# A change to a kernel

A Trainium2 kernel in Tile. Each change is traced through the code before it is run; then its result is given, and at the end why.

## The inputs

From the reference program:

~~~python
D_MODEL = 1024
BATCH = 1
SEQ = 2048
DEPTH = 1
CHUNK = 64
SUB_CHUNK = 16
N_SUB = CHUNK // SUB_CHUNK
N_MEM = 256
M_HEADS = 4
M_DK = 128
M_DV = 128
M_QK = M_HEADS * M_DK
M_WIDTH = M_HEADS * M_DV
CONV_W = 4
G_HEADS = 4
G_DK = 64
G_DV = 128
G_QK = G_HEADS * G_DK
G_WIDTH = G_HEADS * G_DV
G_RANK = 16
G_TAU = 16.0
MIX_WIDTH = M_WIDTH + G_WIDTH
X_HEADS = 4
X_DH = D_MODEL // X_HEADS
D_FF = 4 * D_MODEL
ALPHA = (2.0 * DEPTH) ** 0.25
BETA = (8.0 * DEPTH) ** -0.25
LN_EPS = 1e-5
IN_SIZES = (M_QK, M_QK, M_WIDTH, M_WIDTH, M_HEADS, M_HEADS, G_QK, G_QK, G_WIDTH, G_WIDTH, G_RANK)
IN_COLS = sum(IN_SIZES)
IN_SPLITS = tuple(int(s) for s in np.cumsum(IN_SIZES)[:-1])
kernel_name = "hymba_mlstm_gla_deepnorm_memxattn"
_first_inputs = setup_inputs
_narrow_inputs = setup_inputs
~~~

The reference program's inputs, by name, type and shape:

~~~text
x: float32 [1, 2048, 1024]
mem: float32 [1, 256, 1024]
ln_in_g: float32 [1024]
ln_in_b: float32 [1024]
w_in: float32 [1, 1024, 3608]
conv_w: float32 [1, 4, 1024]
conv_b: float32 [1, 1024]
m_i_bias: float32 [1, 4]
m_f_bias: float32 [1, 4]
m_norm_g: float32 [1, 512]
g_lr_w: float32 [1, 16, 256]
g_lr_b: float32 [1, 256]
g_norm_g: float32 [1, 512]
w_out: float32 [1, 1024, 1024]
ln1_g: float32 [1, 1024]
ln1_b: float32 [1, 1024]
x_wq: float32 [1, 1024, 1024]
x_wk: float32 [1, 1024, 1024]
x_wv: float32 [1, 1024, 1024]
x_wo: float32 [1, 1024, 1024]
ln2_g: float32 [1, 1024]
ln2_b: float32 [1, 1024]
w_ff1: float32 [1, 1024, 4096]
w_ff2: float32 [1, 4096, 1024]
ln3_g: float32 [1, 1024]
ln3_b: float32 [1, 1024]
~~~

## The kernel

This version passes the check below. Parts that the changes do not touch are left out, as marked.

~~~python
from contextlib import ExitStack
import numpy as np
import concourse.bass as bass
from concourse import bass_isa, mybir
from concourse._compat import with_exitstack
from concourse.masks import make_identity
F32 = mybir.dt.float32
F16 = mybir.dt.float16
I32 = mybir.dt.int32
U8 = mybir.dt.uint8
AF = mybir.ActivationFunctionType
ALU = mybir.AluOpType
AX = mybir.AxisListType
P = 128
T = 2048
D = 1024
KC = D // P
NT = T // P
TB = 512
# ... lines 20 to 51 left out
def layer_kernel(ctx: ExitStack, tc, a, out):
# ... lines 53 to 55 left out
    sm = ctx.enter_context(tc.tile_pool(name="sm", bufs=3))
    wst = ctx.enter_context(tc.tile_pool(name="wst", bufs=1))
# ... lines 58 to 73 left out
    h0_d = [dram.tile([P, D], F32, name=f"h0_d{i}") for i in range(NT)]
    ah2_d = [dram.tile([P, D], F32, name=f"ah2_d{i}") for i in range(NT)]
    y_d = [dram.tile([CPB, P, 8, 2, P], F16, name=f"y_d{b}") for b in range(NB)]
    h2_d = [dram.tile([P, 7, D], F16, name=f"h2_d{i}") for i in range(NT // 2)]
    w1_d = [dram.tile([4, P, 2048], F16, name=f"w1_d{j}") for j in range(NJ)]
    w2_d = [dram.tile([2, P, 2048], F16, name=f"w2_d{j}") for j in range(NJ)]
# ... lines 80 to 82 left out
    wqk_d = [dram.tile([2, P, 2048], F16, name=f"wqk_d{h}") for h in range(4)]
    vo_d = [dram.tile([2, P, 2048], F16, name=f"vo_d{h}") for h in range(4)]
    def pow2(mx, name, k=1, bufs=4, pool=None, bits=14):
        pool = pool or sm
        e = sm.tile([P, k], I32, name="p2e")
        n = sm.tile([P, k], I32, name="p2n")
        s = pool.tile([P, k], I32, name=f"{name}_s", bufs=bufs)
        v = pool.tile([P, k], I32, name=f"{name}_i", bufs=bufs)
        nc.vector.tensor_scalar(e, mx.bitcast(I32), EXP_FIELD, None, ALU.bitwise_and)
        nc.vector.tensor_scalar(n, e, float(64 << 23), -1.0, ALU.max, ALU.mult)
        nc.vector.tensor_scalar(s, n, float((254 + bits) << 23), None, ALU.add)
        nc.vector.tensor_scalar(v, e, float(64 << 23), float(bits << 23), ALU.max, ALU.subtract)
        return s.bitcast(F32), v.bitcast(F32)
# ... lines 96 to 107 left out
    def all_max(mx):
        r = sm.tile([P, 1], F32, name="amx")
        nc.gpsimd.partition_all_reduce(r, mx, P, bass_isa.ReduceOp.absmax)
        return r
# ... lines 112 to 118 left out
    def split_with(stg, s, hi, lo, pool=False):
        if pool:
            nc.scalar.activation(stg, stg, AF.Copy, scale=s)
            nc.scalar.copy(hi, stg)
            nc.gpsimd.tensor_tensor(lo, stg, hi, ALU.subtract)
        else:
            nc.scalar.activation(hi, stg, AF.Copy, scale=s)
            nc.vector.scalar_tensor_tensor(lo, stg, s, hi, ALU.mult, ALU.subtract)
    def w_pair(pool=None):
        pool = pool or wsp
        return pool.tile([P, 2048], F16, name="whi"), pool.tile([P, 2048], F16, name="wlo")
    def prep(src, inv_other=None, pool=False, stg=None, pair=None):
        stg = load_stage(src, stg)
        mx = sm.tile([P, 1], F32, name="wmx")
        hi, lo = pair or w_pair()
        absmax(mx, stg)
        s, v = pow2(all_max(mx), "w", bufs=10)
        split_with(stg, s, hi, lo, pool)
# ... lines 137 to 140 left out
        return hi, lo, v
# ... lines 142 to 147 left out
    def gb_load(pool, g, b, name):
        gt = pool.tile([P, D], F32, name=f"g_{name}")
        bt = pool.tile([P, D], F32, name=f"b_{name}")
# ... lines 151 to 153 left out
    def ln_scale(gt, bt, name, bits=14):
# ... lines 155 to 159 left out
        s, inv = pow2(bd, name, bufs=1, pool=const, bits=bits)
        nc.scalar.activation(gt, gt, AF.Copy, scale=s)
        nc.scalar.activation(bt, bt, AF.Copy, scale=s)
# ... lines 163 to 165 left out
    def layer_norm(x, gt, bt, spread=False):
        st = sm.tile([P, 2, 6], F32, name="st")
        mv = sm.tile([P, 2], F32, name="mv")
        rs = sm.tile([P, 2], F32, name="rs")
        for i in range(2):
            nc.vector.bn_stats(st[:, i, :], x[:, i * 512:(i + 1) * 512])
        nc.vector.bn_aggr(mv, st.rearrange("p a b -> p (a b)"))
        nc.vector.tensor_scalar(rs[:, 0:1], mv[:, 1:2], EPS, None, ALU.add)
        nc.gpsimd.tensor_tensor(rs[:, 1:2], rs[:, 0:1], mhalf[:, 0:1], ALU.pow)
        if spread:
            nm = sm.tile([P, 1], F32, name="amx")
            nc.vector.scalar_tensor_tensor(nm, mv[:, 0:1], -1.0, rs[:, 1:2], ALU.mult, ALU.mult)
            nc.scalar.activation(x, x, AF.Identity, scale=rs[:, 1:2], bias=nm)
# ... lines 179 to 181 left out
        nc.vector.scalar_tensor_tensor(x, x, mv[:, 0:1], gt, ALU.subtract, ALU.mult)
        nc.vector.scalar_tensor_tensor(x, x, rs[:, 1:2], bt, ALU.mult, ALU.add)
    def hilo(x, hs, scale):
        nc.scalar.activation(hs[:, 0], x, AF.Copy, scale=scale)
        nc.vector.scalar_tensor_tensor(hs[:, 1], x, scale, hs[:, 0], ALU.mult, ALU.subtract)
# ... lines 187 to 195 left out
    with ExitStack() as actx:
# ... lines 197 to 199 left out
        hT = [slab([P, CPB, 2, KC, P], F16) for b in range(2)]
        pxctx, p1ctx = ExitStack(), ExitStack()
        px = pxctx.enter_context(tc.tile_pool(name="px", bufs=1, reuse_waits="tile", side="right"))
        p1 = p1ctx.enter_context(tc.tile_pool(name="p1", bufs=1, reuse_waits="tile", side="right"))
        est = slab([P, 2, 2048], F32)
        ew = slab([P, 4, 2048], F16)
        gt, bt = gb_load(p1, a["ln_in_g"], a["ln_in_b"], "in")
        inv_h0, ai_h0 = ln_scale(gt, bt, "h0")
        def ln_in(i):
            x = p1.tile([P, D], F32, name="x", bufs=NX)
            nc.sync.dma_start(x, a["x"][i * P:(i + 1) * P, :])
            layer_norm(x, gt, bt)
            b, ii = divmod(i, CPB)
            hs = p1.tile([P, 2, D], F16, name="hs", bufs=NHS)
            hilo1(x, hs, nc.vector)
            to_T(hT[b][:, ii].rearrange("p s k t -> p (s k) t"), hs.rearrange("p s d -> p (s d)"))
# ... lines 216 to 218 left out
        wg_h = p1.tile([P, KC, 48], F16, name="wg_h")
        wg_l = p1.tile([P, KC, 48], F16, name="wg_l")
        gmx = sm.tile([P, 1], F32, name="wmx")
        absmax(gmx, wg)
        s_wg, v_wg = pow2(all_max(gmx), "wg", bufs=1, pool=const)
# ... lines 224 to 240 left out
        s_ym, inv_ym = pow2(bm2, "ym", bufs=1, pool=const)
        def gates(b):
# ... lines 243 to 246 left out
            nc.scalar.activation(gs, pg[0:48, :], AF.Copy, scale=inv_g[0:48])
# ... lines 248 to 252 left out
        def inproj_fm(b, w, n0, dst, scale):
            pq = ps_mm()
            hi, lo = (t.rearrange("p (k n) -> p k n", k=KC) for t in w)
            mm3(pq, [(hi[:, k, n0:n0 + P], lo[:, k, n0:n0 + P], hT[b][:, :, 0, k, :], hT[b][:, :, 1, k, :])
                     for k in range(KC)])
            nc.scalar.activation(dst, pq, AF.Copy, scale=scale)
        def inproj_tm(b, w, cb):
            hi, lo = (t.rearrange("p (k n) -> p k n", k=KC) for t in w)
            for u in range(2):
                pv = ps_mm()
                for v in range(2):
                    i = u * 2 + v
                    mm3(pv[:, v * 256:(v + 1) * 256],
                        [(hT[b][:, i, 0, k, :], hT[b][:, i, 1, k, :], hi[:, k, :], lo[:, k, :]) for k in range(KC)])
# ... lines 267 to 273 left out
        def m_inproj(h, b, w):
            (qh, ql, qv), (vh, vl, vv) = w
            qk = []
            for j in range(2):
# ... lines 278 to 291 left out
                qk.append(cv)
# ... lines 293 to 295 left out
            def cb(u, pv):
                nc.scalar.activation(v1[:, u * 2:u * 2 + 2, 0:P], pv[:, :, 0:P], AF.Copy, scale=vv)
                nc.scalar.activation(sg[:, u * 2:u * 2 + 2, :], pv[:, :, P:2 * P], AF.Sigmoid, scale=vv)
# ... lines 299 to 302 left out
        def gate_math():
# ... lines 304 to 312 left out
            nc.scalar.activation(y, y, AF.Exp, scale=-1.0)
# ... lines 314 to 393 left out
        def m_rec(h, b, blk, u):
# ... lines 395 to 417 left out
            st = sm.tile([P, CPB, 6], F32, name="mst", bufs=2)
            mv = sm.tile([P, CPB, 2], F32, name="mmv")
            for c in range(CPB):
                nc.vector.bn_stats(st[:, c], num[:, c, 0:P])
                nc.vector.bn_aggr(mv[:, c], st[:, c])
# ... lines 423 to 426 left out
            t1 = sm.tile([P, CPB], F32, name="mt1")
            nc.vector.tensor_tensor(t1, r, r, ALU.mult)
            nc.vector.tensor_tensor(t1, t1, mv[:, :, 1], ALU.mult)
            nc.vector.tensor_scalar(t1, t1, EPS, None, ALU.add)
            t2 = sm.tile([P, CPB], F32, name="mt2")
            nc.gpsimd.tensor_tensor(t2, t1, mhalf[:, 0:CPB], ALU.pow)
            nc.vector.scalar_tensor_tensor(t2, t2, s_ym, r, ALU.mult, ALU.mult)
            y = rk[0].tile([P, CPB, P], F32, name="y", bufs=1)
            for c in range(CPB):
                nc.vector.tensor_scalar(y[:, c], num[:, c, 0:P], mv[:, c, 0:1], t2[:, c:c + 1], ALU.subtract, ALU.mult)
            nc.vector.tensor_tensor(y, y, sg, ALU.mult)
            y_out(h, b, y)
        def y_out(h, b, y):
            yh = rk[0].tile([P, CPB, 2, P], F16, name="yh")
# ... lines 441 to 470 left out
        def g_inproj(p, b, w):
# ... lines 472 to 482 left out
            def cbv(u, pv):
                for j in range(2):
                    nc.scalar.activation(vs[j][:, u * 2:u * 2 + 2, :], pv[:, :, j * P:(j + 1) * P], AF.Copy, scale=vv)
            def cbg(u, pv):
                for j in range(2):
                    nc.scalar.activation(zg[j][:, u * 2:u * 2 + 2, :], pv[:, :, j * P:(j + 1) * P], AF.Silu, scale=gv)
# ... lines 489 to 499 left out
            s_t, i_t = pow2(bd, "gy", k=CPB)
# ... lines 501 to 503 left out
        def g_gate(u):
# ... lines 505 to 510 left out
            t1 = p2.tile([P, TB], F32, name="t1")
            bc = p2.tile([P, TB], F32, name="bc", bufs=2)
            nc.vector.tensor_scalar(t1, pz, G["glb"][:, p:p + 1], 0.0, ALU.add, ALU.min)
            nc.scalar.activation(bc, pz, AF.Abs, bias=G["glb"][:, p:p + 1])
            nc.scalar.activation(bc, bc, AF.Exp, scale=-1.0)
            nc.scalar.activation(bc, bc, AF.Ln, bias=1.0)
            nc.gpsimd.tensor_tensor(t1, t1, bc, ALU.subtract)
            for c in range(CPB):
                cs = slice(c * P, (c + 1) * P)
                nc.vector.tensor_tensor_scan(bc[:, cs], G["one"], t1[:, cs], 0.0, ALU.mult, ALU.add)
            bcs[u] = bc
        def g_rec(p, b, blk, u):
# ... lines 523 to 526 left out
            for li_, m in enumerate(LEVELS):
# ... lines 528 to 536 left out
                nc.scalar.activation(x, x, AF.Exp, scale=0.0625)
                nc.vector.tensor_tensor(x4[:, :, 1], x4[:, :, 1], q4[:, :, 1], ALU.mult)
                nc.gpsimd.tensor_tensor(x4[:, :, 0], x4[:, :, 0], k4[:, :, 0], ALU.mult)
                xh = p2.tile([P, TB], F16, name="lxh", bufs=3)
                xl = p2.tile([P, TB], F16, name="lxl", bufs=3)
# ... lines 542 to 564 left out
            nc.scalar.activation(e0, bc, AF.Exp, scale=0.0625)
# ... lines 566 to 572 left out
            nc.scalar.activation(kg, kg, AF.Exp, scale=0.0625)
# ... lines 574 to 626 left out
        def x_mem():
# ... lines 628 to 630 left out
            s, v = pow2(all_max(mx), "mem", bufs=1, pool=const)
            hi = px.tile([P, 2048], F16, name="mem_h")
            lo = px.tile([P, 2048], F16, name="mem_l")
            split_with(stg, s, hi, lo)
            xm["v"] = (hi.rearrange("p (k n) -> p k n", k=KC), lo.rearrange("p (k n) -> p k n", k=KC), v)
# ... lines 636 to 648 left out
        def x_a(n):
            h, side = divmod(n, 2)
            mh, ml, mv = xm["v"]
# ... lines 652 to 658 left out
            nc.scalar.activation(kf, pk, AF.Copy, scale=w1[2])
            mx = sm.tile([P, 1], F32, name="kmx")
            absmax(mx, kf)
            s, v = pow2(all_max(mx), "kf")
            kh = px.tile([P, 2, 256], F16, name="kh")
            kl = px.tile([P, 2, 256], F16, name="kl")
# ... lines 665 to 668 left out
        def x_b(n):
# ... lines 670 to 673 left out
            if wo_:
                hi, lo = (wo_.tile([P, 2048], F16, name=f"xo{j}", bufs=1) for j in range(2))
            else:
                hi, lo = w_pair()
            for u in range(4):
# ... lines 679 to 690 left out
                nc.scalar.activation(hi[:, us], pw, AF.Copy, scale=float(2.0 ** -23))
                nc.vector.scalar_tensor_tensor(lo[:, us], pw, float(2.0 ** -23), hi[:, us], ALU.mult, ALU.subtract)
            dst = wqk_d[h] if side == 0 else vo_d[h]
            nc.sync.dma_start(dst[0], hi)
            nc.sync.dma_start(dst[1], lo)
        def b_out_weights(bw):
# ... lines 697 to 701 left out
            mx1 = sm.tile([P, 1], F32, name="wmx")
            nc.vector.tensor_tensor(mx1, mx[:, 0:1], mx[:, 1:2], ALU.max)
            s_wo, v_wo = pow2(all_max(mx1), "wo", bufs=1, pool=const)
            for i in (1, 0, 2, 3):
                if i != 1:
                    stg = load_stage(a["w_out"][i])
                hi = bw.tile([P, 2, D], F16, name=f"wo_h{i}")
                lo = bw.tile([P, 2, D], F16, name=f"wo_l{i}")
                s = s_wo
                if i >= 2:
                    mx1 = sm.tile([P, 1], F32, name="wmx")
                    absmax(mx1, stg)
                    s, v = pow2(all_max(mx1), f"wo{i}", bufs=1, pool=const)
                    nc.vector.tensor_scalar(inv_y[:, i - 2], inv_y[:, i - 2], v, None, ALU.mult)
                split_with(stg, s, hi.rearrange("p a b -> p (a b)"), lo.rearrange("p a b -> p (a b)"))
                wo[2 * i] = (hi[:, 0], lo[:, 0])
                wo[2 * i + 1] = (hi[:, 1], lo[:, 1])
# ... lines 719 to 723 left out
        def b_x_weights():
            out = []
            for src, k in ((wqk_d, KC), (vo_d, 2)):
                dst = []
                for h2 in range(2):
                    t = slab([P, 2, 2, k, 2048 // k], F16)
                    for hh in range(2):
                        for s_ in range(2):
                            nc.sync.dma_start(t[:, hh, s_], src[h2 * 2 + hh][s_].rearrange("p (k n) -> p k n", k=k))
                        dst.append([t[:, hh, 0], t[:, hh, 1]])
                out.append(dst)
            return out
        rs_, es_ = {}, {}
        def s1(i, pool):
            yt = wsp.tile([P, 8, 2, P], F16, name="whi")
            to_T(yt.rearrange("p f s t -> p (f s) t"), y_d[i // CPB][i % CPB].rearrange("p f s t -> p (f s t)"))
            r = rr.tile([P, D], F32, name="r") if i % 6 < 2 else pool.tile([P, D], F32, name="r", bufs=4)
            nc.gpsimd.dma_start(r, h0_d[i])
            nc.scalar.activation(r, r, AF.Copy, scale=ai_h0)
# ... lines 743 to 749 left out
            hs = wsp.tile([P, 2, D], F16, name="whi")
            hilo1(r, hs, nc.vector)
            h1T = wsp.tile([P, 2, KC * P], F16, name="wlo")
            to_T(h1T.rearrange("p s (k t) -> p (s k) t", t=P), hs.rearrange("p s d -> p (s d)"))
            nc.scalar.activation(r, r, AF.Copy, scale=ai_h1)
# ... lines 755 to 792 left out
        hT += [slab([P, CPB, 2, KC, P], F16) for b in (2, 3)]
# ... lines 794 to 811 left out
        for u in range(len(units)):
# ... lines 813 to 829 left out
            if nx < 8:
                x_a(nx)
                xa.append(nx)
# ... lines 833 to 835 left out
            if units[u] == ("g", 1, NB - 1):
                gla.close()
                rr = ctx.enter_context(tc.tile_pool(name="rr", bufs=2, reuse_waits="tile", side="right"))
                bw = b2ctx.enter_context(tc.tile_pool(name="bw", bufs=1, reuse_waits="tile", side="right"))
# ... lines 840 to 843 left out
    with ExitStack() as bctx:
# ... lines 845 to 857 left out
        def s2(i):
# ... lines 859 to 863 left out
            for u in range(2):
# ... lines 865 to 874 left out
                for v in range(2):
                    h = u * 2 + v
                    nc.scalar.activation(e[:, h], pp[:, v * 256:(v + 1) * 256], AF.Exp, scale=c4[:, h:h + 1],
# ... lines 878 to 881 left out
            hs = bx.tile([P, 2, D], F16, name="hs2")
            for h in range(4):
                hilo(e[:, h], hs[:, :, h * NMEM:(h + 1) * NMEM], r4[:, h:h + 1])
            pT = bx.tile([P, 2, KC * P], F16, name="pT")
            to_T(pT.rearrange("p s (k t) -> p (s k) t", t=P), hs.rearrange("p s d -> p (s d)"))
            es_[i] = pT
        def s3(i):
# ... lines 889 to 901 left out
            t1, t2, t3, t4 = (fm[:, k * 512:(k + 1) * 512] for k in range(4))
            a0, a1, c0, c1_ = r0[:, 0:512], r0[:, 512:D], r1[:, 0:512], r1[:, 512:D]
            nc.gpsimd.tensor_tensor(t1, c0, a0, ALU.subtract)
            nc.gpsimd.tensor_tensor(t3, c1_, c0, ALU.subtract)
            nc.vector.tensor_tensor(t2, c1_, t1, ALU.subtract)
            nc.vector.tensor_tensor(t4, a1, t2, ALU.subtract)
            for k, src in ((0, r0), (2, c1_), (3, fm[:, 0:D]), (5, fm[:, D:2 * D])):
                n = src.shape[-1] // 512
                hs = bx.tile([P, 2, 2, 512], F16, name="hs3", bufs=2)[:, 0:n]
# ... lines 911 to 914 left out
            for ii, rr in ((i - 1, r0), (i, r1)):
                nc.scalar.activation(rr, rr, AF.Copy, scale=ai_h2)
                nc.gpsimd.dma_start(ah2_d[ii], rr)
        even = [None]
        c1ctx = ExitStack()
        forms, acc = {}, [None] * NT
        ORDER = (0, 4, 5, 3, 1, 2, 6)
        def c_form(t, half, f):
            for p in range(4):
                to_T(t[:, p].rearrange("p s k t -> p (s k) t"), h2_d[half * 4 + p][:, f])
            forms[half, f] = t
        def form_tile(pool, name):
            return pool.tile([P, 4, 2, 4, P], F16, name=name)
        def form_stage(t):
            return t.bitcast(F16).rearrange("p (i s k t) -> p i s k t", i=4, s=2, k=4)
        wv = inv_y.rearrange("p a b -> p (a b)")
        w1t, w2t, stgs, us = {}, {}, [None, None], []
# ... lines 932 to 942 left out
        def w1_tasks(j, stg):
# ... lines 944 to 948 left out
            def bound():
                q["m"] = sm.tile([P, 1], F32, name="wmx")
                sq_bound(q["m"], stg, sh)
            def scale():
                q["s"], v = pow2r(all_max(q["m"]), "w", bufs=10, bits=12)
                nc.vector.tensor_tensor(wv[:, j:j + 1], v, inv_h2, ALU.mult)
            def split_a():
                split_with(stg[:, 0:D], q["s"], ah[:, 0:D], al[:, 0:D])
            def split_b():
                split_with(a22, q["s"], ah[:, D:D + 512], al[:, D:D + 512])
                for d, t in ((2, ah), (3, al)):
                    nc.sync.dma_start(w1_d[j][d][:, 0:1536], t[:, 0:1536])
            def sums_a():
                nc.gpsimd.tensor_tensor(a22, a21, a22, ALU.add)
                nc.gpsimd.tensor_tensor(a21, a11, a21, ALU.subtract)
            def sums_b():
                nc.gpsimd.tensor_tensor(a11, a22, a11, ALU.subtract)
                nc.gpsimd.tensor_tensor(a12, a12, a11, ALU.subtract)
            def split_s():
                nc.scalar.activation(sh, stg, AF.Copy, scale=q["s"])
            def split_l(n):
                ns = slice(n * D, (n + 1) * D)
                nc.vector.scalar_tensor_tensor(sl[:, ns], stg[:, ns], q["s"], sh[:, ns], ALU.mult, ALU.subtract)
                if n == 0:
                    return
                if j + 1 < NJ:
                    w1_load(j + 1)
                for d, t in ((0, sh), (1, sl)):
                    nc.sync.dma_start(w1_d[j][d], t)
            def last():
                split_with(stg, q["s"], sh, sl)
                for d, t in ((0, sh), (1, sl)):
                    nc.sync.dma_start(w1_d[j][d], t)
            return dict(bound=bound, scale=scale, split_a=split_a, split_b=split_b, sums_a=sums_a, sums_b=sums_b,
                        split_s=split_s, split_l=split_l, last=last)
        def w1_load(j):
            nc.sync.dma_start(stgs[0] if j == 0 else stgs[1], a["w_ff"][2 * j])
        def w2_load(j):
            nc.sync.dma_start(stgs[0], a["w_ff"][2 * j + 1])
        def w1_reload(j):
            w1_new(j)
            (sh, sl), (ah, al) = w1t[j]
            for d, t in enumerate((sh, sl, ah[:, 0:1536], al[:, 0:1536])):
                nc.sync.dma_start(t, w1_d[j][d][:, 0:t.shape[-1]])
        def w2_tasks(j):
            stg = stgs[0]
            hi, lo = w2t[j]
            q = {}
            def bound():
                q["m"] = sm.tile([P, 1], F32, name="wmx")
                sq_bound(q["m"], stg, hi)
            def scale():
                q["s"], v = pow2r(all_max(q["m"]), "w", bufs=10)
                nc.vector.tensor_copy(wv[:, NJ + j:NJ + j + 1], v)
            def split():
                split_with(stg, q["s"], hi, lo)
                if j + 1 < NJ:
                    w2_load(j + 1)
                for d, t in ((0, hi), (1, lo)):
                    nc.sync.dma_start(w2_d[j][d], t)
            return dict(bound=bound, scale=scale, split=split)
        def w2_reload(j):
            for d in range(2):
                nc.sync.dma_start(w2t[j][d], w2_d[j][d])
        def ffn1(j, half, extra):
            fs = w1_forms(j)
            def prod(wn, f, odd):
                wh, wl = fs[wn]
                t = forms[half, f]
                bank = ps_o() if odd else ps_mm()
                mm3(bank, [(wh[:, k], wl[:, k], t[:, :, 0, k, :], t[:, :, 1, k, :]) for k in range(4)])
                return bank
            def tasks(k):
                for t in extra.get(k, ()):
                    t()
            c11, u2, u3, c22 = zt
            mx = sm.tile([P, 4], F32, name="zmx")
            def relu2(k):
                nc.scalar.activation(zt[k], zt[k], AF.Relu)
                nc.scalar.activation(zt[k], zt[k], AF.Square, accum_out=mx[:, k:k + 1])
            nc.scalar.copy(c11, prod("A11", 0, 0))
            tasks(0)
            nc.vector.tensor_tensor(u2, prod("S2", 4, 1), c11, ALU.add)
            tasks(1)
            nc.vector.tensor_tensor(u3, prod("S3", 5, 0), u2, ALU.add)
            tasks(2)
            nc.scalar.copy(c22, prod("S1", 3, 1))
            nc.gpsimd.tensor_tensor(u2, u2, c22, ALU.add)
            nc.gpsimd.tensor_tensor(c22, c22, u3, ALU.add)
            tasks(3)
            nc.vector.tensor_tensor(c11, prod("A12", 1, 0), c11, ALU.add)
            relu2(0)
            relu2(3)
            tasks(4)
            nc.vector.tensor_tensor(u2, prod("S4", 2, 1), u2, ALU.add)
            relu2(1)
            tasks(5)
            nc.vector.tensor_tensor(u3, prod("A22", 6, 0), u3, ALU.add)
            relu2(2)
            tasks(6)
            return mx
        def u_tasks(j, mx, u):
            q = {}
# ... lines 1052 to 1064 stand in the diff
            if i == NT:
                b2ctx.close()
                c1 = c1ctx.enter_context(tc.tile_pool(name="c1", bufs=1, reuse_waits="tile", side="right"))
                for f in ORDER[:5]:
                    c_form(form_tile(c1, f"hf{f}"), 0, f)
            if i == 2:
                s2(0)
            if i - 1 < NT:
                s2(i - 1)
            if i == NT:
                za, zb = slab([P, 4096], F32), slab([P, 4096], F32)
                stgs[1] = za[:, 0:2048]
                zt += [za[:, 2048 + k * 512:2560 + k * 512] for k in range(4)]
                for n, f in enumerate(ORDER[5:]):
                    c_form(form_stage(zb[:, n * 2048:(n + 1) * 2048]), 0, f)
                w1_load(1)
            if i == NT + 1:
                mx_0 = ffn1(0, 0, {})
            s3(i - 2)
            if i == NT - 2:
                stgs[0] = wst.tile([P, 2048], F32, name="stg")
                w1_new(0)
                w1_load(0)
                t = w1_tasks(0, stgs[0])
                for k in ("bound", "scale", "split_a", "split_b", "sums_a", "sums_b"):
                    t[k]()
                t["last"]()
    with ExitStack() as cctx:
        cctx.enter_context(c1ctx)
        cc_ = cctx.enter_context(tc.tile_pool(name="cc", bufs=1, reuse_waits="tile"))
# ... lines 1095 to 1109 stand in the diff
            uh, ul, iv = uu
            w2h, w2l = (t.rearrange("p (k n) -> p k n", k=2) for t in w2)
            for n in range(2):
                ns = slice(n * 512, (n + 1) * 512)
                po = ps_s()
                mm3(po, [(uh[:, 2 * f + q, p * P:(p + 1) * P], ul[:, 2 * f + q, p * P:(p + 1) * P], w2h[:, f, ns],
                          w2l[:, f, ns]) for f in range(2)])
# ... lines 1117 to 1132 stand in the diff
                    nc.scalar.activation(x, x, AF.Identity, scale=rs[:, 1:2], bias=nm)
                    nc.gpsimd.tensor_tensor(x, x, g3, ALU.mult)
                    nc.gpsimd.tensor_tensor(x, x, b3_, ALU.add)
                else:
                    nc.vector.scalar_tensor_tensor(x, x, mv[:, 0:1], g3, ALU.subtract, ALU.mult)
                    nc.vector.scalar_tensor_tensor(x, x, rs[:, 1:2], b3_, ALU.mult, ALU.add)
                nc.sync.dma_start(out[ii * P:(ii + 1) * P, :], x)
            return stats, apply
        for ii in range(8):
            c_acc(ii)
        stgs[0] = wst.tile([P, 2048], F32, name="stg")
        w2_load(0)
# ... lines 1145 to 1151 stand in the diff
            t1["bound"]()
            t1["scale"]()
            t1["split_a"]()
            t1["split_b"]()
            t1["sums_a"]()
            t1["sums_b"]()
# ... lines 1158 to 1167 stand in the diff
            slots = None
            for half in range(2):
                for j in range(NJ):
                    if half == 0 and j == 0:
                        continue
                    n += 1
                    ex = {}
                    if half == 0:
                        w2t[j] = [w2s[n % 2][:, k] for k in range(2)]
                        t2 = w2_tasks(j)
                        if j + 1 < NJ:
                            w1_new(j + 1)
# ... lines 1180 to 1190 stand in the diff
                                ex[k - 1] = [lambda k=k: c_form(slots[k], 1, ORDER[k])]
# ... lines 1192 to 1209 stand in the diff
                    if half == 1 and j < NJ - 1 or half == 1:
                        w2_reload(j)
                    ut = u_tasks(j, mx, u)
                    if half == 1 and j >= NJ - 2:
                        for t in ut:
# ... lines 1215 to 1239 stand in the diff
                items = pend
                if k == 0:
                    for kk in (0, 1):
                        for p_ in pend[:2]:
                            ffn2_tile(8 + kk, *p_, kk)
                if k < 2:
                    items = pend[2:]
                for p_ in items:
                    ffn2_tile(8 + k, *p_, k)
                if ln:
                    ln()
                st_, ln = ln3(8 + k, k % 2 == 0)
                st_()
            ln()
def host_arrays(inp):
    def tk(w):
        k, n = w.shape
        return w.reshape(k // P, P, n).transpose(1, 0, 2).reshape(P, -1)
    x = inp["x"][0]
    w_in = inp["w_in"][0]
    mixb = []
    for h in range(4):
        c = slice(h * P, (h + 1) * P)
        mixb.append(tk(np.concatenate([w_in[:, 0:512][:, c], w_in[:, 512:1024][:, c]], 1)))
        mixb.append(tk(np.concatenate([w_in[:, 1024:1536][:, c], w_in[:, 1536:2048][:, c]], 1)))
    for p in range(2):
        c = slice(p * P, (p + 1) * P)
        c2 = slice(p * 256, (p + 1) * 256)
        mixb.append(tk(np.concatenate([w_in[:, 2056:2312][:, c], w_in[:, 2312:2568][:, c]], 1)))
        mixb.append(tk(w_in[:, 2568:3080][:, c2]))
        mixb.append(tk(w_in[:, 3080:3592][:, c2]))
    wgate = tk(np.concatenate([w_in[:, 2048:2056], np.zeros((D, 24), w_in.dtype), w_in[:, 3592:3608]], 1))
    wx = []
    for h in range(4):
        c = slice(h * 256, (h + 1) * 256)
        wx += [tk(inp["x_wk"][0][:, c]), tk(inp["x_wq"][0][:, c].T), tk(inp["x_wv"][0][:, c]), tk(inp["x_wo"][0][c, :])]
    wff = []
    for j in range(NJ):
        c = slice(j * FB, (j + 1) * FB)
        w1 = tk(inp["w_ff1"][0][:, c]).reshape(P, KC, 2, P).transpose(0, 2, 1, 3).reshape(P, -1)
        wff += [w1, tk(inp["w_ff2"][0][c, :])]
    conv = np.concatenate([inp["conv_w"][0], inp["conv_b"]], 0)
    conv = conv.T.reshape(8, P, 5).transpose(1, 0, 2).reshape(P, 40)
    cneg = np.where(np.arange(P)[:, None] <= np.arange(P)[None, :], 0.0, -1e30).astype(np.float32)
    arr = dict(
        x=x, memT=tk(inp["mem"][0].T), w_mix=np.stack(mixb), w_gate=wgate,
        gate_b=np.stack([np.repeat(inp["m_i_bias"][0], 16), np.repeat(inp["m_f_bias"][0], 16)], 1),
        conv=conv, m_norm_g=inp["m_norm_g"][0], g_norm_g=inp["g_norm_g"][0],
        g_lr_w=inp["g_lr_w"][0], g_lr_b=inp["g_lr_b"][0].reshape(2, P).T,
        w_out=np.stack([tk(inp["w_out"][0][i * 256:(i + 1) * 256]) for i in range(4)]),
        w_x=np.stack(wx), w_ff=np.stack(wff),
        ln_in_g=inp["ln_in_g"], ln_in_b=inp["ln_in_b"],
        ln1_g=inp["ln1_g"][0], ln1_b=inp["ln1_b"][0], ln2_g=inp["ln2_g"][0], ln2_b=inp["ln2_b"][0],
        ln3_g=inp["ln3_g"][0], ln3_b=inp["ln3_b"][0],
        lmask=level_masks(), cneg=cneg,
    )
    return {k: np.ascontiguousarray(v) for k, v in arr.items()}
def kernel(**inputs):
    import concourse.bacc as bacc
    import concourse.tile as tile
    from concourse.bass_utils import run_bass_kernel_spmd
    inp = {k: np.asarray(v) for k, v in inputs.items()}
    nc = bacc.Bacc("TRN2", target_bir_lowering=False, num_devices=1)
    arr = host_arrays(inp)
    feeds, aps = {}, {}
    for k, v in arr.items():
        feeds[f"in_{k}"] = v
        aps[k] = nc.dram_tensor(f"in_{k}", v.shape, mybir.dt.from_np(v.dtype), kind="ExternalInput").ap()
    out = nc.dram_tensor("out_0", (T, D), F32, kind="ExternalOutput").ap()
    with tile.TileContext(nc) as tc:
        layer_kernel(tc, aps, out)
    r = run_bass_kernel_spmd(nc, [feeds], core_ids=[0])
    return np.asarray(r.results[0]["out_0"]).reshape(1, T, D)
~~~

## The check

Each version is built for the chip and then run in the instruction-level simulator with its race detector on. The run must end, and the outputs must be finite and agree with the reference within bounds. A version can fail by a data race, a semaphore race, a deadlock, NaN or inf, wrong values, a read of memory that it has not written, or a refusal by the build. The simulator fills memory that was never written with NaN and refuses most reads of bytes that still belong to an earlier tile. Tile gives a tile its slot at its first write; tiles of one tag take their slots in the order in which the code first writes them, while other ready work may be reordered; a deadlock over slots is found when the kernel is built. The race detector takes semaphore waits and drains, with what follows from them, as order. Queue order serves between TensorE's matmuls and transposes, except in the row-tile case below; on another engine it does not order a compute instruction's write after an earlier compute instruction's read, whatever the distance. It also counts as data races, when nothing orders them, two engines on one PSUM bank and 32-partition quadrant, reads included; two matmuls from different row tiles of one tiling mode into one bank and quadrant; and two Pool instructions in which different Q7 cores both read or both write the same 16 partitions, the cores being counted from each operand's start partition. A wait on an engine's compute instruction covers its earlier compute instructions. Most reads of SBUF or PSUM bytes last written under another tensor's name are refused, padding included.

## Change 1, to the kernel above

~~~diff
--- before.py
+++ after.py
@@ -1052,13 +1052,14 @@
             def scale():
                 mx1 = sm.tile([P, 1], F32, name="umx")
                 nc.vector.tensor_reduce(mx1, mx, axis=AX.X, op=ALU.max)
-                q["s"], v = pow2(all_max(mx1), "u")
+                q["s"], q["v"] = pow2(all_max(mx1), "u")
+            def scale_v():
                 iv1 = wv[:, j:j + 1]
-                nc.vector.tensor_scalar(u[2], v, iv1, iv1, ALU.mult, ALU.mult)
+                nc.vector.tensor_scalar(u[2], q["v"], iv1, iv1, ALU.mult, ALU.mult)
                 nc.vector.tensor_tensor(u[2], u[2], wv[:, NJ + j:NJ + j + 1], ALU.mult)
             def split(k):
                 split_with(zt[k], q["s"], u[0][:, k], u[1][:, k])
-            return [scale] + [lambda k=k: split(k) for k in range(4)]
+            return [scale] + [lambda k=k: split(k) for k in range(4)] + [scale_v]
         for i in range(2, NT + 2):
             if i < NT:
                 s1(i, bx)
@@ -1095,15 +1096,18 @@
         accs = []
         for n in range(2):
             t = slab([P, 4, D], F32)
+            if n == 0:
+                pool3 = [t[:, 2 * k:2 * k + 2].rearrange("p a b -> p (a b)") for k in range(2)]
             accs += [t[:, i] for i in range(4)]
         accs += [rr.tile([P, D], F32, name="r") for k in range(2)]
         ua, ub = (cc_.tile([P, 2, 4, TB], F16, name=f"u{k}") for k in "ab")
         w2s = [cc_.tile([P, 2, 2048], F16, name=f"w2{k}") for k in range(2)]
         spare = form_tile(cc_, "hs")
+        pool3 = [a_.bitcast(F16) for a_ in pool3]
         uiv = [sm.tile([P, 1], F32, name=f"uiv{k}", bufs=1) for k in range(3)]
         ubuf = [(t[:, 0], t[:, 1], iv) for t, iv in zip((ua, ub), uiv)]
         def c_acc(ii):
-            acc[ii] = accs[ii % len(accs)]
+            acc[ii] = accs[ii % 8]
             nc.sync.dma_start(acc[ii], ah2_d[ii])
         def ffn2_tile(ii, uu, w2, k):
             p, q = divmod(ii % 8, 2)
@@ -1117,16 +1121,21 @@
                 nc.vector.scalar_tensor_tensor(acc[ii][:, ns], po, iv, acc[ii][:, ns], ALU.mult, ALU.add)
         def ln3(ii, spread):
             x = acc[ii]
-            st = sm.tile([P, 2, 6], F32, name="st")
-            mv = sm.tile([P, 2], F32, name="mv")
-            rs = sm.tile([P, 2], F32, name="rs")
+            st, mv, rs = [], [], []
             def stats():
+                st.append(sm.tile([P, 2, 6], F32, name="st"))
+                mv.append(sm.tile([P, 2], F32, name="mv"))
+                rs.append(sm.tile([P, 2], F32, name="rs"))
+                body(st[0], mv[0], rs[0])
+            def body(st, mv, rs):
                 for i in range(2):
                     nc.vector.bn_stats(st[:, i, :], x[:, i * 512:(i + 1) * 512])
                 nc.vector.bn_aggr(mv, st.rearrange("p a b -> p (a b)"))
                 nc.vector.tensor_scalar(rs[:, 0:1], mv[:, 1:2], EPS, None, ALU.add)
                 nc.gpsimd.tensor_tensor(rs[:, 1:2], rs[:, 0:1], mhalf[:, 0:1], ALU.pow)
             def apply():
+                finish(mv[0], rs[0])
+            def finish(mv, rs):
                 if spread:
                     nm = sm.tile([P, 1], F32, name="amx")
                     nc.vector.scalar_tensor_tensor(nm, mv[:, 0:1], -1.0, rs[:, 1:2], ALU.mult, ALU.mult)
@@ -1145,7 +1154,7 @@
         g3, b3_ = gb_load(cc_, a["ln3_g"], a["ln3_b"], "3")
         with tc.manual_schedule():
             w2t[0] = [w2s[0][:, k] for k in range(2)]
-            t2 = w2_tasks(0)
+            t20 = w2_tasks(0)
             u0 = u_tasks(0, mx_0, ubuf[0])
             w1_new(1)
             t1 = w1_tasks(1, stgs[1])
@@ -1158,10 +1167,7 @@
             t1["split_s"]()
             t1["split_l"](0)
             t1["split_l"](1)
-            t2["bound"]()
-            t2["scale"]()
-            t2["split"]()
-            for t in u0:
+            for t in u0[:5]:
                 t()
             pend = [(ubuf[0], w2t[0])]
             n = 0
@@ -1180,11 +1186,15 @@
                             t1 = w1_tasks(j + 1, stgs[1])
                             t1["bound"]()
                             t1["scale"]()
-                            ex = {0: [t2["bound"], t1["split_a"]], 1: [t1["split_b"], t1["sums_a"], t2["scale"]],
-                                  2: [t1["sums_b"], t2["split"]], 4: [t1["split_s"]]}
+                            ta = t20 if j == 1 else t2
+                            ex = {0: [ta["bound"], t1["split_a"]], 1: [t1["split_b"], t1["sums_a"], ta["scale"]],
+                                  2: [t1["sums_b"], ta["split"]], 4: [t1["split_s"]]}
+                            if j == 1:
+                                ex[3] = [u0[5]]
                         else:
                             w1_reload(0)
-                            slots = [spare, form_stage(stgs[1])] + [forms[0, f] for f in ORDER]
+                            slots = [forms[0, f] for f in ORDER[:4]]
+                            slots = [spare, form_stage(stgs[1]), slots[0], form_stage(stgs[0])] + slots[1:]
                             ex = {0: [lambda: c_form(slots[1], 1, ORDER[1]), t2["bound"], t2["scale"]],
                                   1: [t2["split"], lambda: c_form(slots[2], 1, ORDER[2])]}
                             for k in range(3, 7):
@@ -1192,18 +1202,22 @@
                     else:
                         w2t[j] = [w2s[n % 2][:, k] for k in range(2)]
                         if j == NJ - 1:
-                            w2t[j] = [forms[0, ORDER[6]].rearrange("p i s k t -> p (i s k t)")[:, k * 2048:(k + 1) * 2048]
+                            w2t[j] = [pool3[0][:, k * 2048:(k + 1) * 2048]
                                       for k in range(2)]
                         if j + 1 < NJ:
                             w1_reload(j + 1)
+                        if 1 <= j <= 4:
+                            (sa, la), (sb, lb) = old[2 * j - 2:2 * j]
+                            ex = {0: [sa], 1: [la], 3: [sb], 4: [lb]}
                     u = ubuf[n % 2]
                     if half == 1 and j == NJ - 1:
-                        uc = forms[0, ORDER[5]].rearrange("p i s k t -> p (i s k t)").rearrange(
-                            "p (s k t) -> p s k t", s=2, k=4)
+                        uc = pool3[1].rearrange("p (s k t) -> p s k t", s=2, k=4)
                         u = (uc[:, 0], uc[:, 1], uiv[2])
                     e2 = {}
                     if half == 0 and j + 1 < NJ:
                         e2 = {0: [lambda: t1["split_l"](0)], 1: [lambda: t1["split_l"](1)]}
+                        if j == 1:
+                            e2.update({4: [t2["bound"]], 5: [t2["scale"]], 6: [t2["split"]]})
                     mx = ffn1(j, half, ex)
                     if half == 0 and j == NJ - 4:
                         c_form(spare, 1, ORDER[0])
@@ -1215,25 +1229,24 @@
                             t()
                         pend.append((u, w2t[j]))
                         continue
-                    lo, ln = (0 if half == 0 or j == 0 else 8), None
+                    lo = 0 if half == 0 or j == 0 else 8
                     for k in range(8):
                         ffn2_tile(lo + k, *pend[0], k)
-                        if half == 1 and j == 0:
-                            if ln:
-                                ln()
-                                if k - 1 + 10 < 16:
-                                    c_acc(k - 1 + 10)
-                            st_, ln = ln3(k, k % 4 != 0)
-                            st_()
                         for t in e2.get(k, ()):
                             t()
                         if 2 <= k and ut:
                             ut.pop(0)()
-                    if ln:
-                        ln()
+                    for t in ut:
+                        t()
                     if half == 0 and j == NJ - 1:
-                        for ii in (8, 9):
+                        accs[:] = [*accs[8:10]]
+                        for f in ORDER[4:]:
+                            t = forms[0, f].rearrange("p i s k t -> p (i s k t)").bitcast(F32)
+                            accs += [t[:, 0:D], t[:, D:2 * D]]
+                        for ii in range(8, 16):
                             c_acc(ii)
+                    if half == 1 and j == 0:
+                        old = [ln3(k, False) for k in range(8)]
                     pend = [(u, w2t[j])]
             ln = None
             for k in range(8):
~~~

### Trace

1. The diff in order.
 - `u_tasks`: `scale` stores `q["v"]`, and a sixth task `scale_v` writes `u[2]`.
 - Accumulators: `pool3` is a set of F16 views of the first `[P, 4, D]` slab, and `c_acc` indexes `ii % 8`.
 - `ln3`: tiles of tags `st`, `mv`, `rs` are made inside `stats`.
 - Prologue: `t20` is no longer run there, and only `u0[:5]` runs.
 - `j == 1` gets `t20` and `u0[5]` in `ex`, and its own `t2` in `e2`.
 - `slots`: `stgs[0]` joins, and three half-0 forms leave.
 - Last block: W2 and u move to `pool3`.
 - Half-0 LN3 moves into `ffn1` of half 1, `j` 1 to 4.
 - Accumulators 8 to 15 all load at the end of half 0.

2. Is W2 block 0 ready before use? At `j == 1`, `ta = t20`. Its bound runs at task 0, its scale at 1, its split at 2, and `u0[5]` at 3. `scale` writes `wv[:, NJ]` through `nc.vector.tensor_copy(wv[:, NJ + j:NJ + j + 1], v)` with `j = 0`, and `scale_v` reads that column two tasks later. The split fills `w2s[0]`. The first reader is `ffn2_tile(lo + k, *pend[0], k)` after `ffn1(1, 0, ex)`, with `pend[0] = (ubuf[0], w2t[0])`. Both `w2s[0]` and `uiv[0]` are written by then.

3. Does the single staging buffer `stgs[0]` stay consistent? `w2_load(0)` comes before the section. The split of `t20` issues `w2_load(1)`. For `j == 1`, `t2 = w2_tasks(1)`, and `e2` runs its bound, scale and split at k = 4, 5, 6. The split fills `w2s[1]` and issues `w2_load(2)`. At `j == 2`, `ta` is `w2_tasks(2)`, into `w2s[0]`, whose last reader was the ffn2 pass of `j == 1`. At `j == NJ - 1` the split issues no load. Each block is read before the next load, and the order between the DMA and the split's engines is a tracked dependency on one tile.

4. Does `ut` run in the right order and fully? It has six entries. The pops at k = 2 to 7 take scale, four splits, then `scale_v`. At `j == 1`, `scale_v` at k = 7 needs `wv[:, NJ + 1]`, written at k = 5 by `t2["scale"]`. `u[2]` is `uiv[1]` while the pass reads `uiv[0]`. The added `for t in ut` finds an empty list. In half 1 at `j` `NJ - 2` and `NJ - 1`, the loop over `ut` calls all six, `scale_v` last.

5. Can a tag run out of slots under the manual order?
 - `q["v"]` is tag `u_i`, bufs 4. The one of `u0` lives from the prologue to task 3 of `j == 1`, and no other `"u"` pair is written between.
 - `"w"` has bufs 10. Around `j == 1` the live scales are the next W1 block's and one W2 block's, with single-digit allocations between first write and last use.
 - `wmx` is consumed by `all_max` at once.
 - `zmx` with bufs 3 is read by the next `scale`.
 - The `ln3` tiles are now made in `stats`: at half 1, tasks 0/1 and 3/4 form stats/apply pairs, one live at a time against 3. The eight `ln3` objects in `old` hold no tile before that.
 - In the final loop at most two sets live.
 No tag closes a cycle.

6. Slots at half 0, `j == NJ - 1`. With ORDER (0,4,5,3,1,2,6) the list is spare, stgs[1], form 0, stgs[0], form 4, form 5, form 3, which is seven entries. Writes go by task:
 - task 0 to `stgs[1]`, whose W1 split ended in the previous `e2`;
 - task 1 to form 0, read by product 0;
 - task 2 to `stgs[0]`, after `t2["split"]` at task 1;
 - task 3 to form 4, read by product 1;
 - task 4 to form 5, product 2;
 - task 5 to form 3, product 3.
 Every write follows the last reader in code. `form_stage(stgs[0])` casts 2048 F32 to 4096 F16 = 4·2·4·128, as for `stgs[1]`.

7. Do the new accumulators collide with live forms? After `ffn1(NJ - 1, 0, ex)` and its ffn2 pass, `accs[:] = [*accs[8:10]]` keeps the two `rr` tiles. Forms 1, 2, 6 (`ORDER[4:]`) each give 4096 F16 = 2048 F32 = two rows of D, so six more and eight in all. `ii % 8` maps 8 to 15 onto 0 to 7. Half-1 forms sit in spare, both stages and forms 0, 4, 5, 3, disjoint from 1, 2, 6. Form 6's last reader is product 6 of that `ffn1`. `acc[0..7]` still reference the slab rows, since list mutation does not alter the stored views. Each row is loaded by DMA before any ffn2 pass reads it, under the same tensor as the view.

8. Is half 0 finished correctly? At half 1, `j == 0`, `lo = 0` adds the last block, then `old` captures `acc[k]`. For `j` = 1, 2, 3, 4 the slices are 0:2, 2:4, 4:6, 6:8, eight in total. Each apply writes `out`. From `j == 1`, `lo = 8`, so nothing adds to tiles 0 to 7 afterwards.

9. `pool3` against rows 0 to 3. `pool3[0]` covers rows 0 and 1, and `pool3[1]` rows 2 and 3. They are written at half 1, `j == NJ - 1` by `w2_reload` and the u splits. The output DMAs of tiles 0 to 3 were issued at `j` 1 and 2. The u splits are ScalarE and VectorE writes, which the DMA queue does not order after the output DMAs' reads, so the completion wait matters. `pool3` is a view of the same slab, so the dependency tracker sees the write after the DMA's read. Shapes: 4096 F16 splits as 2×2048 for W2 and 2·4·512 for u, both matching.

10. Engines and closures. `scale_v` is the same Vector work, with no PSUM operand. `body` and `finish` take the tiles as arguments, and `mv[0]` indexes the list filled in `stats`. `ex` in half 1 starts as `{}`. The arithmetic of LN3 with `spread=False` gives the same function. SBUF growth is nil: only views were added.

11. The riskiest new access is the last block's reuse of rows 0 to 3 after their output DMA. It is closed by the slab view in `pool3` and the applies at `j` 1 and 2. Next is `stgs[0]` as a form, closed by `t2["split"]` one task earlier. The helpers `slab` and `sq_bound` are left out, but nothing printed conflicts with them. The forecast is a pass.

Verdict before the run: it passes the check (chance of passing: 86 in 100).

### Result

The version passed the check. It also gave the right result on a Trainium2 chip.

## Why change 1 passed

A near version produced NaN or inf:

~~~text
NonfiniteError: hf1_16228 has 980 nan elements, 1.495361328125%
~~~

From that version to this one:

~~~diff
--- before.py
+++ after.py
@@ -1194,5 +1194,6 @@
                         else:
                             w1_reload(0)
-                            slots = [spare, form_stage(stgs[1])] + [forms[0, f] for f in ORDER]
+                            slots = [forms[0, f] for f in ORDER[:4]]
+                            slots = [spare, form_stage(stgs[1]), slots[0], form_stage(stgs[0])] + slots[1:]
                             ex = {0: [lambda: c_form(slots[1], 1, ORDER[1]), t2["bound"], t2["scale"]],
                                   1: [t2["split"], lambda: c_form(slots[2], 1, ORDER[2])]}
~~~

The case turns on which buffers stay free once half 1's forms are in place. At the end of half 0 the change rebuilds `accs` from `for f in ORDER[4:]`, the storage of forms 1, 2 and 6, and `c_acc` loads F32 rows there. With `ORDER = (0, 4, 5, 3, 1, 2, 6)`, `slots[k]` serves k up to 6. The line `slots = [spare, form_stage(stgs[1]), slots[0], form_stage(stgs[0])] + slots[1:]` gives exactly seven places: spare, both stages, and forms 0, 4, 5, 3. These are disjoint from the accumulators. `stgs[0]` is free because `t2["split"]` at task 1 precedes its form at task 2.

The near version used `[forms[0, f] for f in ORDER]` after two places, so `slots[6]` was form 1's tile, `hf1`. Half 1's last form was written there at task 5. Then `c_acc(10)` and `c_acc(11)` put F32 rows over it, and half 1's product "A22" read it as F16.

The message fits: 980 at 1.495361328125% is 65536 elements, the size of one operand `t[:, :, s, k, :]`, 128·4·128. Low halves of F32 words read as F16 have an all-ones exponent about once in 32, so about 1.56% of all elements. The order was tracked, so it is wrong data, not a race. The rule comes from the code: one buffer, two live owners.

The trace in hindsight. The forecast was right. Steps 6 and 7 decided it: they listed the seven slots, including `stgs[0]` at task 2, and found them "disjoint from 1, 2, 6", which is exactly the property the near version lacked. Step 11 ranked the reuse of rows 0 to 3 as riskiest and this overlap not at all, though the near run shows it to be the place that broke. One detail of step 5 is false: `wmx` is not consumed by `all_max` at once. In the W2 tasks of the blocks before the last, `bound` writes it and `scale` reads it one task later (tasks 0 and 1, or k = 4 and 5), with no other `wmx` written between, so the tag's 3 slots still suffice. The pass settles the doubts over `pool3`, the tag slots in step 5 and the delayed `t20`. Steps 9 and 11 rested on the left-out `slab`, step 11 also on `sq_bound`, and step 5 on the left-out `pow2r`.

To carry over. When a change turns the storage of old forms into accumulators, list every later tenant of those tiles by index and confirm that no form still to be read in the next half sits in one of them.
